# Chunk-to-chunk state recurrence: the state product accumulated in PSUM on the fresh term, with the scaled copy moved from the vector engine to the scalar engine

A Trainium2 kernel in raw Bass, reviewed for correctness before it was run.

## The reference

~~~python
import jax, jax.numpy as jnp
from jax import lax
import numpy as np
D_MODEL = 2048
BATCH = 1
SEQ = 1024
DEPTH = 1
D_MIX = D_MODEL
HEAD_DIM = 64
RWKV_WIDTH = D_MIX // 2
RWKV_HEADS = RWKV_WIDTH // HEAD_DIM
DECAY_LORA = 64
ICLR_LORA = 64
ATTN_WIDTH = D_MIX - RWKV_WIDTH
ATTN_Q_HEADS = ATTN_WIDTH // HEAD_DIM
GQA_GROUP = 8
ATTN_KV_HEADS = ATTN_Q_HEADS // GQA_GROUP
KV_WIDTH = ATTN_KV_HEADS * HEAD_DIM
WINDOW = 128
BLOCK = 128
RMS_EPS = 1e-5
LNX_EPS = 64e-5
NEG_INF = -1e30
RWKV_COLS = 4 * RWKV_WIDTH + DECAY_LORA + ICLR_LORA
ATTN_COLS = 2 * ATTN_WIDTH + 2 * KV_WIDTH
IN_COLS = RWKV_COLS + ATTN_COLS
kernel_name = "hymba_rwkv7_swa_sink_alibi_block"
def rmsnorm(x, gain):
    xf = x.astype(jnp.float32)
    y = xf * lax.rsqrt(jnp.mean(xf * xf, axis=-1, keepdims=True) + RMS_EPS)
    return (y * gain.astype(jnp.float32)).astype(x.dtype)
def token_shift_lerp(p, mu):
    prev = jnp.pad(p[:, :-1], ((0, 0), (1, 0), (0, 0)))
    return p + (prev - p) * mu
def rwkv7_scan(r, decay, k, v, kk, a):
    B, T, H, N = r.shape
    b = kk * a
    xs = tuple(jnp.swapaxes(t, 0, 1) for t in (r, decay, k, v, kk, b))
    def step(S, inp):
        r_t, w_t, k_t, v_t, kk_t, b_t = inp
        sa = -jnp.einsum('bhvk,bhk->bhv', S, kk_t)
        S = S * w_t[:, :, None, :] + sa[..., None] * b_t[:, :, None, :] + v_t[..., None] * k_t[:, :, None, :]
        y = jnp.einsum('bhvk,bhk->bhv', S, r_t)
        return S, y
    S0 = jnp.zeros((B, H, N, N), jnp.float32)
    _, ys = lax.scan(step, S0, xs)
    return jnp.swapaxes(ys, 0, 1)
def rwkv7_group(p, mu, w0, w_up, a0, a_up, k_k, k_a, r_k, lnx_gain, lnx_bias):
    B, T, _ = p.shape
    H, N = RWKV_HEADS, HEAD_DIM
    p = token_shift_lerp(p, mu)
    cuts = [RWKV_WIDTH, 2 * RWKV_WIDTH, 3 * RWKV_WIDTH, 3 * RWKV_WIDTH + DECAY_LORA,
            3 * RWKV_WIDTH + DECAY_LORA + ICLR_LORA]
    r, k, v, wd, ad, g = jnp.split(p, cuts, axis=-1)
    w_log = -jax.nn.softplus(-(w0 + jnp.tanh(wd) @ w_up)) - 0.5
    decay = jnp.exp(-jnp.exp(w_log))
    a = jax.nn.sigmoid(a0 + ad @ a_up)
    kk = (k * k_k).reshape(B, T, H, N)
    kk = kk / jnp.maximum(jnp.linalg.norm(kk, axis=-1, keepdims=True), 1e-12)
    k = k * (1.0 + (a - 1.0) * k_a)
    rh, kh, vh = (t.reshape(B, T, H, N) for t in (r, k, v))
    y = rwkv7_scan(rh, decay.reshape(B, T, H, N), kh, vh, kk, a.reshape(B, T, H, N))
    mean = jnp.mean(y, axis=-1, keepdims=True)
    var = jnp.mean(jnp.square(y - mean), axis=-1, keepdims=True)
    y = ((y - mean) * lax.rsqrt(var + LNX_EPS)).reshape(B, T, RWKV_WIDTH) * lnx_gain + lnx_bias
    bonus = jnp.sum(rh * kh * r_k, axis=-1, keepdims=True) * vh
    y = y + bonus.reshape(B, T, RWKV_WIDTH)
    return y * jax.nn.silu(g)
def alibi_slopes(n_heads):
    h = jnp.arange(1, n_heads + 1, dtype=jnp.float32)
    return jnp.exp2(-8.0 * h / n_heads)
def swa_sink_alibi_group(p, sinks):
    B, T, _ = p.shape
    nb = T // BLOCK
    cuts = [ATTN_WIDTH, ATTN_WIDTH + KV_WIDTH, ATTN_WIDTH + 2 * KV_WIDTH]
    q, k, v, g = jnp.split(p, cuts, axis=-1)
    qb = q.reshape(B, nb, BLOCK, ATTN_KV_HEADS, GQA_GROUP, HEAD_DIM)
    def band(t):
        tb = t.reshape(B, nb, BLOCK, ATTN_KV_HEADS, HEAD_DIM)
        prev = jnp.concatenate([jnp.zeros_like(tb[:, :1]), tb[:, :-1]], axis=1)
        return jnp.concatenate([prev, tb], axis=2)
    kw, vw = band(k), band(v)
    s = jnp.einsum('bnqhgd,bnkhd->bnhgqk', qb, kw) * (HEAD_DIM ** -0.5)
    qi = jnp.arange(BLOCK)[:, None]
    kj = jnp.arange(2 * BLOCK)[None, :]
    dist = BLOCK + qi - kj
    blk = jnp.arange(nb)[:, None, None]
    valid = (dist >= 0) & (dist < WINDOW) & ((blk - 1) * BLOCK + kj[None] >= 0)
    slopes = alibi_slopes(ATTN_Q_HEADS).reshape(ATTN_KV_HEADS, GQA_GROUP)
    s = s - slopes[:, :, None, None] * dist.astype(jnp.float32)
    s = jnp.where(valid[None, :, None, None], s, NEG_INF)
    sink = jnp.broadcast_to(sinks.reshape(ATTN_KV_HEADS, GQA_GROUP)[None, None, :, :, None, None],
                            s.shape[:-1] + (1,))
    prob = jax.nn.softmax(jnp.concatenate([s, sink], axis=-1), axis=-1)[..., :-1]
    o = jnp.einsum('bnhgqk,bnkhd->bnqhgd', prob, vw).reshape(B, T, ATTN_WIDTH)
    return o * jax.nn.silu(g)
def setup_inputs(seed: int = 0) -> dict:
    key = jax.random.key(seed)
    ks = jax.random.split(key, 20)
    f32 = jnp.float32
    L = DEPTH
    x = jax.random.normal(ks[0], (BATCH, SEQ, D_MODEL), f32)
    norm_gain = 1.0 + 0.05 * jax.random.normal(ks[1], (L, D_MODEL), f32)
    w_in = jax.random.normal(ks[2], (L, D_MODEL, IN_COLS), f32) * D_MODEL ** -0.5
    mu_rwkv = jax.random.uniform(ks[3], (L, RWKV_COLS), f32)
    w0 = jax.random.uniform(ks[4], (L, RWKV_WIDTH), f32, minval=-4.0, maxval=1.0)
    w_up = jax.random.normal(ks[5], (L, DECAY_LORA, RWKV_WIDTH), f32) * 0.5 * DECAY_LORA ** -0.5
    a0 = 0.5 * jax.random.normal(ks[6], (L, RWKV_WIDTH), f32)
    a_up = jax.random.normal(ks[7], (L, ICLR_LORA, RWKV_WIDTH), f32) * 0.5 * ICLR_LORA ** -0.5
    k_k = 0.85 + 0.05 * jax.random.normal(ks[8], (L, RWKV_WIDTH), f32)
    k_a = 1.0 + 0.05 * jax.random.normal(ks[9], (L, RWKV_WIDTH), f32)
    r_k = -0.04 + 0.02 * jax.random.normal(ks[10], (L, RWKV_HEADS, HEAD_DIM), f32)
    lnx_gain = 1.0 + 0.05 * jax.random.normal(ks[11], (L, RWKV_WIDTH), f32)
    lnx_bias = 0.01 * jax.random.normal(ks[12], (L, RWKV_WIDTH), f32)
    attn_sinks = 0.5 * jax.random.normal(ks[13], (L, ATTN_Q_HEADS), f32)
    w_out = jax.random.normal(ks[14], (L, D_MIX, D_MODEL), f32) * D_MIX ** -0.5
    final_gain = 1.0 + 0.05 * jax.random.normal(ks[15], (D_MODEL,), f32)
    return {"x": x, "norm_gain": norm_gain, "w_in": w_in, "mu_rwkv": mu_rwkv, "w0": w0,
            "w_up": w_up, "a0": a0, "a_up": a_up, "k_k": k_k, "k_a": k_a, "r_k": r_k,
            "lnx_gain": lnx_gain, "lnx_bias": lnx_bias, "attn_sinks": attn_sinks,
            "w_out": w_out, "final_gain": final_gain}
def reference(x, norm_gain, w_in, mu_rwkv, w0, w_up, a0, a_up, k_k, k_a, r_k,
              lnx_gain, lnx_bias, attn_sinks, w_out, final_gain):
    f32 = jnp.float32
    for l in range(DEPTH):
        h = rmsnorm(x, norm_gain[l])
        proj = (h @ w_in[l]).astype(f32)
        p_rwkv, p_attn = proj[..., :RWKV_COLS], proj[..., RWKV_COLS:]
        y_rwkv = rwkv7_group(p_rwkv, mu_rwkv[l].astype(f32), w0[l].astype(f32),
                             w_up[l].astype(f32), a0[l].astype(f32), a_up[l].astype(f32),
                             k_k[l].astype(f32), k_a[l].astype(f32), r_k[l].astype(f32),
                             lnx_gain[l].astype(f32), lnx_bias[l].astype(f32))
        y_attn = swa_sink_alibi_group(p_attn, attn_sinks[l].astype(f32))
        mix = jnp.concatenate([y_rwkv, y_attn], axis=-1).astype(x.dtype)
        x = x + mix @ w_out[l]
    return rmsnorm(x, final_gain)
_drawn_inputs = setup_inputs
def setup_inputs(seed=0):
    import zlib
    import numpy as np
    out = dict(_drawn_inputs(seed))
    spreads = {}
    factors = {'w_up': 4.345,
     'k_k': 32.098,
     'k_a': 3.496,
     'r_k': 4.218,
     'lnx_gain': 3.563,
     'lnx_bias': 26.272,
     'attn_sinks': 6.888}
    for name, (base, spread) in spreads.items():
        noise = np.random.default_rng([zlib.crc32(name.encode()), seed]).standard_normal(out[name].shape)
        drawn = base * np.exp(spread * noise) if base else spread * noise
        out[name] = __import__('jax').numpy.asarray(drawn.astype(out[name].dtype))
    for name, factor in factors.items():
        out[name] = (out[name] * factor).astype(out[name].dtype)
    return out
~~~

## The kernel before

This version passed the check below.

Parts that the change does not touch are left out, as marked.

~~~python
import math
from contextlib import ExitStack
import concourse.bass as bass
import numpy as np
from concourse import mybir
F32 = mybir.dt.float32
F32R = mybir.dt.float32r
U8 = mybir.dt.uint8
ALU = mybir.AluOpType
ACT = mybir.ActivationFunctionType
AX = mybir.AxisListType.X
P = 128
T = 1024
D = 2048
KC = D // P
HD = 64
PAIRS = 8
HEADS = 2 * PAIRS
LORA = 64
RW = PAIRS * P
AW = PAIRS * P
KVW = 2 * HD
RWKV_COLS = 4 * RW + 2 * LORA
TILES = (RWKV_COLS + 2 * AW + 2 * KVW) // P
C = 64
BT = 128
SUB = 16
HALF = T // 2
NB = HALF // BT
NCH = HALF // C
BH = 2 * NB
QK = KC // 4
DECAY = math.exp(-0.5)
RMS_EPS = 1e-5
LNX_EPS = 64e-5
PRE = 3
PER = 6
SPAN = 4 * PER
INTERVALS = 2 * PAIRS
# ... lines 40 to 42 left out
SEQS = OUT1 + KC
QUARTERS = 4 * SEQS
FIRST = (0, H1, OUT0, OUT1)
RAW, SPLIT, STAGE, SECOND = 3, 5, 5, 3
TAIL = 38
K_T, V_T, Q_T, GA_T, R_T, G_T = range(6)
PAR = ["mu_r", "mu_k", "mu_v", "mu_g", "w0", "a0", "k_k", "k_a", "r_k", "gain", "bias"]
NPAR = len(PAR)
CONSTS = {}
# ... lines 52 to 56 left out
CONST_COLS = _at
# ... lines 58 to 84 left out
TURNS = ((0, 0), (1, 1), (0, 1), (1, 0))
def many(ap, n):
    return ap.unsqueeze(1).broadcast_to([ap.shape[0], n, ap.shape[1]])
def program(nc, io, scr):
    with ExitStack() as ctx:
        def sb(name, shape, dt=F32):
            return ctx.enter_context(nc.sbuf_tensor(name, shape, dt))
        def sem(name):
            return ctx.enter_context(nc.semaphore(name))
# ... lines 94 to 105 left out
        raw = sb("raw", [P, HALF + 1])
        decay = sb("decay", [P, NCH, C + 1])
        lora = sb("lora", [P, HALF])
        rms = [sb(f"rms{i}", [P, HALF]) for i in range(2)]
# ... lines 110 to 112 left out
        inv2 = sb("inv2", [P, BH])
        pc = sb("pc", [P, 2, NCH])
        eps = sb("eps", [P, 2])
        sinks = sb("sinks", [P, HEADS])
# ... lines 117 to 139 left out
        zs = sb("zs", [P, BH, C])
        wr = sb("wr", [P, BH, C])
        score = sb("score", [P, 4, 2 * BT])
        pt = sb("pt", [P, 2, HALF])
        state = sb("state", [P, PAIRS, HD])
        states = sb("states", [P, NCH + 1, HD])
        sub_ident = sb("sub_ident", [BH * 8, SUB, SUB])
        y = ym[:].rearrange("p (b h) d -> p b h d", h=2)
        ysq = zs
        hs = wr[:].rearrange("p (b h) d -> p b h d", h=2)
        mt = score[:].rearrange("p f (m k) -> p (f m) k", m=2)
        gt = pt[:, 0].rearrange("p (b c t) -> p b c t", b=NB, c=2)
        fresh = pt[:, 1].rearrange("p (m d) -> p m d", d=HD)
        sub_l = x32[0:BH * 8, 0:4].rearrange("p f (a t) -> p (f a) t", t=SUB)
        sub_t = x32[0:BH * 8, 4:8].rearrange("p f t -> p (f t)")
        sub_x = xt[0:BH * 8].rearrange("p (x f) (a t) -> p x (f a) t", x=2, t=SUB)
        sq = [a, s1]
        stage = [[own_stage[0][:], own_stage[1][:], own_stage[2][:], k, sw]] * 3
        kw_f = kw[:].rearrange("p v t -> p (v t)")
        stage.append([own_stage[0][:], own_stage[1][:], own_stage[2][:], kw_f[:, 0:HALF], kw_f[:, HALF:2 * HALF]])
        second = [z[:].rearrange("p m d -> p (m d)") for z in (wr, kkt, zs)]
        second_sq = [score[:, 0:2].rearrange("p f t -> p (f t)"), score[:, 2:4].rearrange("p f t -> p (f t)")]
        sq_sum = pt[:, 0]
        c_sq = [kb[:].rearrange("p b s t -> p (b s t)")[:, i * HALF:(i + 1) * HALF] for i in range(2)]
        c_acc = v
# ... lines 165 to 167 left out
        xn = [[work[:, i] for i in range(8)] + [late[:, i] for i in range(8)],
              flat + [q[:], sa[:], gs[:], bs[:], score_f[:, 0], score_f[:, 1],
                      pt[:, 0], pt[:, 1]]]
        psum = ctx.enter_context(nc.psum_tensor("psum", [P, 8, HALF], F32))
        par1_landed, consts_landed, par_landed = sem("par1_landed"), sem("consts_landed"), sem("par_landed")
# ... lines 173 to 190 left out
        a_full, a_read = sem("a_full"), sem("a_read")
        t_full, t_read = sem("t_full"), sem("t_read")
        l_out, l_in, sub_done, x_out, x_back = (sem("l_out"), sem("l_in"), sem("sub_done"), sem("x_out"),
                                                sem("x_back"))
        s_full, s_read, negmax = sem("s_full"), sem("s_read"), sem("negmax")
        p_ready, p_norm = sem("p_ready"), sem("p_norm")
        pt_full, pt_read = sem("pt_full"), sem("pt_read")
        o_full, mixa_ready, mixa_stored = sem("o_full"), sem("mixa_ready"), sem("mixa_stored")
        z_full, z_read = sem("z_full"), sem("z_read")
        lev_full, lev_read = sem("lev_full"), sem("lev_read")
        u_full, u_read, wr_read = sem("u_full"), sem("u_read"), sem("wr_read")
        mg_full, mt_zero, mt_ready, gt_ready = sem("mg_full"), sem("mt_zero"), sem("mt_ready"), sem("gt_ready")
        n_full, fresh_ready, h_full, h_read = sem("n_full"), sem("fresh_ready"), sem("h_full"), sem("h_read")
        state_full, state_new = sem("state_full"), sem("state_new")
        y_full, y_read = sem("y_full"), sem("y_read")
        y_centred, y_squared, y_var, y_root, y_norm = (sem("y_centred"), sem("y_squared"), sem("y_var"),
                                                       sem("y_root"), sem("y_norm"))
        yt_full, yt_read, mix_ready, mix_stored = sem("yt_full"), sem("yt_read"), sem("mix_ready"), sem("mix_stored")
        xin_landed = [sem(f"xin_landed{i}") for i in range(2)]
        c_squared, c_summed, mean_done, c_rooted = (sem("c_squared"), sem("c_summed"), sem("mean_done"),
                                                    sem("c_rooted"))
        c_rms, c_gained = sem("c_rms"), sem("c_gained")
        scaled, scaled_pool, out_stored = sem("scaled"), sem("scaled_pool"), sem("out_stored")
        steps, pool_steps = sem("steps"), sem("pool_steps")
        inited, pool_inited = sem("inited"), sem("pool_inited")
        apart = sem("apart")
        BY_POOL = 5
        def const(name):
            return cst[:, slice(*CONSTS[name])]
        def p(n, name):
            at = PAR.index(name)
            return par[:, n, at:at + 1]
        def current(gq):
            return [(j, gq - base(j)) for j in range(INTERVALS + 1) if 0 <= gq - base(j) < TAIL]
        def chunk_group(gq):
# ... lines 226 to 230 left out
        with nc.Block() as block:
            @block.sync
            def _(sp):
                def load_w(gq):
                    if gq >= RAW:
                        sp.wait_ge(w_ready, gq - RAW + 1)
                    s, part_ = divmod(gq, 4)
                    src = io["w_in"][s % H1, part_] if s < OUT0 else io["w_out"][(s - OUT0) % KC, part_]
                    sp.dma_start(w_raw[gq % RAW][:], src).then_inc(w_landed[gq % RAW], 16)
                def load_x(ph, c):
                    x = 16 * ph + c
                    if x >= STAGE:
                        sp.wait_ge(x_ready, x - STAGE + 1)
                    if ph == 0 and c >= STAGE:
                        sp.wait_ge(x_squared, c - STAGE + 1)
                    if ph == 1 or ph == 2:
# ... lines 247 to 250 left out
                    if ph < 2:
                        src = io["x_t"][c, :, cols]
                    else:
                        if c < PAIRS:
                            sp.wait_ge(mix_stored, 16 * (PAIRS * (ph - 2) + c + 1))
# ... lines 256 to 315 left out
                def store(h, t):
                    if h == 1 and t < BY_POOL:
                        sp.wait_ge(scaled_pool, t + 1)
                    else:
                        sp.wait_ge(scaled, KC * h + t + 1 - (BY_POOL if h else 0))
                    sp.dma_start(io["out"][t, :, h * HALF:(h + 1) * HALF], xn[h][t]).then_inc(out_stored, 16)
                sp.dma_start(par1[:], io["par1"]).then_inc(par1_landed, 16)
# ... lines 323 to 433 left out
            def _(act):
                def copy(dst, src, scale=1.0):
                    return nc.scalar.activation(dst, src, ACT.Copy, scale=scale)
                def high(gq):
                    act.wait_ge(w_landed[gq % RAW], 16 * (gq // RAW + 1))
                    if gq >= SPLIT:
                        act.wait_ge(w_used, gq - SPLIT + 1)
                    copy(w_hi[gq % SPLIT][:], w_raw[gq % RAW][:]).then_inc(w_high, 1)
                def slices(ph, group):
                    if ph:
                        act.wait_ge(w_used, 4 * (FIRST[ph] - 1) + group + 1)
                    for c in range(4 * group, 4 * group + 4):
                        x = 16 * ph + c
                        act.wait_ge(x_landed[x % STAGE], 16 * (x // STAGE + 1))
                        scale = par1[:, c:c + 1] if ph < 2 else 1.0
                        copy(x_hi[:, c], stage[ph][x % STAGE], scale).then_inc(x_high, 1)
                        if ph == 0:
                            if c >= 2:
# ... lines 452 to 506 left out
                def turned_p(i, rnd):
                    act.wait_ge(pt_full, 2 * i + rnd + 1)
                    act.wait_ge(o_full, 2 * i + rnd)
                    copy(pt[:, 0], psum[:, 4])
                    copy(pt[:, 1], psum[:, 5]).then_inc(pt_read, 1)
                def recurrence(i, at):
                    if at == 3:
                        act.wait_ge(t_full, 4 * i + 1)
                        for m in range(2):
                            act.wait_ge(t_full, 4 * i + m + 1)
                            copy(late[:, 4 + m], psum[:, 6 + m]).then_inc(t_read, 1)
                        act.wait_ge(t_full, 4 * i + 3)
                        for c in range(2):
                            ins = copy(late[vs_rows(c), 6 + c], psum[vs_rows(c), 2])
                        ins.then_inc(t_read, 1)
                        act.wait_ge(t_full, 4 * i + 4)
                        for hh in range(2):
                            rows = head_rows(hh)
                            ins = copy(kkt[rows].rearrange("p m d -> p (m d)"), psum[rows, 4 + hh])
                        ins.then_inc(t_read, 1)
                    if at == 6:
                        for c in range(2):
                            act.wait_ge(z_full, i + 1)
                            ins = copy(zs[:, NB * c:NB * (c + 1)].rearrange("p b d -> p (b d)"),
                                       psum[:, 4 + c, 0:NB * C], -1.0)
                        ins.then_inc(z_read, 1)
# ... lines 533 to 540 left out
                    if at == 18:
                        act.wait_ge(u_full, 2 * i + 1)
                        for c, hh in TURNS:
                            us = us_rows(c)
                            ins = copy(uv[us, c, :, hh], psum[us, 4 + hh, 0:NB * C].rearrange("p (b d) -> p b d", b=NB))
                        ins.then_inc(u_read, 1)
                    if at == 19:
                        act.wait_ge(h_full, i + 1)
                        copy(wr[:].rearrange("p m d -> p (m d)"), psum[:, 7]).then_inc(h_read, 1)
                    if at == 25:
                        act.wait_ge(y_centred, i + 1)
                        nc.scalar.activation(ysq[:], ym[:], ACT.Square).then_inc(y_squared, 1)
                    if at == 27:
                        act.wait_ge(y_var, i + 1)
                        nc.scalar.activation(stat[:, 1], stat[:, 1], ACT.Sqrt, bias=eps[:, 1:2], scale=1.0 / HD
                                             ).then_inc(y_root, 1)
                def square(u):
                    h, t = divmod(u, KC)
                    act.wait_ge(tile_read, OUT0 + u + 1)
                    if u >= 2:
                        act.wait_ge(c_summed, u - 1)
                    nc.scalar.activation(c_sq[u % 2], xn[h][t], ACT.Square).then_inc(c_squared, 1)
                    if h == 1 and t < BY_POOL:
                        act.wait_ge(c_squared, u + 1)
                        copy(xn[1][t], xn[1][t], fgain[:, t:t + 1]).then_inc(c_gained, 1)
                def root(h):
                    act.wait_ge(mean_done, h + 1)
                    act.wait_ge(scaled, KC * h)
                    nc.scalar.activation(rms[0][:], psum[:, 2], ACT.Sqrt, bias=eps[:, 0:1]).then_inc(c_rooted, 1)
                act.wait_ge(inited, 1)
                act.wait_ge(par1_landed, 16)
                for part_ in range(4):
                    high(part_)
                    slices(0, part_)
                act.wait_ge(fgain_landed, 16)
                for gq in range(QUARTERS):
                    if gq + 4 < QUARTERS:
                        high(gq + 4)
                    cg = chunk_group(gq)
                    if cg:
                        slices(*cg)
                    prepare(gq)
                    for j, at in current(gq):
                        if j >= 1:
                            recurrence(j - 1, at)
                        if j < INTERVALS:
                            channels(j, at)
                    u = gq // 4 - OUT0 - 1
                    if u >= 0 and gq % 4 == 1:
                        square(u)
                    if gq == 4 * OUT1 + 5:
# ... lines 592 to 595 left out
            def _(dve):
# ... lines 597 to 605 left out
                def slices(ph, group):
                    for c in range(4 * group, 4 * group + 4):
# ... lines 608 to 610 left out
                        if ph < 2:
                            ins = nc.vector.scalar_tensor_tensor(x_lo[:, c], src, par1[:, c:c + 1], hi,
                                                                 ALU.mult, ALU.subtract)
                        else:
                            ins = nc.vector.tensor_tensor(x_lo[:, c], src, hi, ALU.subtract)
                        ins.then_inc(x_ready, 1)
                def read_tile(s, dst, scale=None):
                    dve.wait_ge(w_used, 4 * s + 4)
                    if scale is None:
                        then(nc.vector.tensor_tensor(dst, psum[:, s % 2], rms[s // H1][:], ALU.mult))
                    else:
                        then(nc.vector.scalar_tensor_tensor(dst, psum[:, s % 2], scale, rms[s // H1][:],
                                                            ALU.mult, ALU.mult))
                    dve.sem_inc(tile_read, 1)
                def evicted(s, h, col):
# ... lines 626 to 628 left out
                    if h == 0:
                        nc.vector.tensor_copy(carry[:, col:col + 1], raw[:, HALF:HALF + 1])
                def shift(dst, mu):
                    then(nc.vector.tensor_tensor(dst, raw[:, 0:HALF], raw[:, 1:HALF + 1], ALU.subtract))
                    then(nc.vector.scalar_tensor_tensor(dst, dst, mu, raw[:, 1:HALF + 1], ALU.mult, ALU.add))
                def shifted(s, h, col, dst, mu):
                    evicted(s, h, col)
                    shift(dst, mu)
# ... lines 637 to 758 left out
                def softmax_scores(i, rnd):
# ... lines 760 to 763 left out
                    for hh in range(2):
                        slope = 2.0 ** (-8.0 * (2 * n + hh + 1) / HEADS)
                        for bb in range(2):
                            dist = const("dist0" if h == 0 and rnd == 0 and bb == 0 else "dist")
                            ins = nc.vector.scalar_tensor_tensor(
                                score[:, 2 * bb + hh], dist, -slope, psum[:, 6 + hh, bb * 2 * BT:(bb + 1) * 2 * BT],
                                ALU.mult, ALU.add)
                    then(ins)
                    dve.sem_inc(s_read, 1)
# ... lines 773 to 783 left out
                def softmax_norm(i, rnd):
                    dve.wait_ge(p_ready, 2 * i + rnd + 1)
                    then(nc.vector.tensor_tensor(part[:], top[:, 2], top[:, 3], ALU.add))
                    then(nc.vector.reciprocal(part[:], part[:]))
                    for x in range(4):
# ... lines 789 to 796 left out
                def level(i, lev):
# ... lines 798 to 800 left out
                    for x in range(2):
                        part_ = psum[:, (6, 6, 6, 4, 6)[lev] + x, 0:NB * C].rearrange("p (b t) -> p b t", b=NB)
                        if lev in (0, 3):
                            mask = const("m16" if lev == 0 else "m32")
                            ins = nc.vector.tensor_tensor(ym[:, NB * x:NB * (x + 1)], part_, many(mask, NB), ALU.mult)
                        elif lev == 2:
                            ins = nc.vector.tensor_tensor(x32[:, x::2], x16[:, x::2], part_, ALU.subtract)
                        else:
                            old = x16_t if lev == 1 else xt
                            rows = head_rows(x)
                            for c in range(2):
                                at = slice(NB * c, NB * (c + 1))
                                ins = nc.vector.tensor_tensor(xt[rows, at], old[rows, at], part_[us_rows(c)],
                                                              ALU.subtract)
                    then(ins)
                    dve.sem_inc(lev_read, 1)
                def transition(i):
                    j = i % 2
                    dve.wait_ge(mg_full, i + 1)
                    dve.wait_ge(mt_zero, i + 1)
                    for c in range(2):
                        for hh in range(2):
                            rows = slice(hh * HD, (hh + 1) * HD)
                            ins = nc.vector.tensor_tensor(
                                mt[rows, c::2, rows], many(const("ident")[rows, rows], NB),
                                psum[rows, 4 + c, 0:NB * HD].rearrange("p (b t) -> p b t", b=NB), ALU.subtract)
                    then(ins)
                    dve.sem_inc(mt_ready, 1)
                    dve.wait_ge(n_full, i + 1)
                    then(nc.vector.tensor_tensor(fresh, psum[:, 6].rearrange("p (m d) -> p m d", d=HD),
                                                 pc[:, j].unsqueeze(2).broadcast_to([P, NCH, HD]), ALU.mult))
                    dve.sem_inc(fresh_ready, 1)
                    for c in range(2):
                        ins = nc.vector.tensor_tensor(
                            gt[:, :, c], qr[:, :, 3 * c],
                            psum[:, 4 + c, NB * HD:2 * NB * HD].rearrange("p (b t) -> p b t", b=NB), ALU.subtract)
                    then(ins)
                    dve.sem_inc(gt_ready, 1)
                def chain(i, m):
                    n = i % PAIRS
                    dve.wait_ge(state_full, NCH * i + m + 1)
                    dst = states[:, m + 1] if m < NCH - 1 else state[:, n]
                    then(nc.vector.scalar_tensor_tensor(dst, psum[:, 7, 0:HD], pc[:, i % 2, m:m + 1], fresh[:, m],
                                                        ALU.mult, ALU.add))
                    dve.sem_inc(state_new, 1)
                def recurrence(i, at):
                    if at == 0:
                        masked(i, 0)
                    if at == 1:
                        masked(i, 1)
                    if at == 5:
                        softmax_scores(i, 0)
                    if at == 6:
                        softmax_top(i, 0)
                    if at == 8:
                        softmax_norm(i, 0)
                    if at == 9:
# ... lines 858 to 872 left out
                    if at == 17:
                        level(i, 4)
                        then(nc.vector.tensor_copy(states[:, 0], state[:, i % PAIRS]))
                    if at == 18:
                        dve.wait_ge(u_full, 2 * i + 2)
                        for hh in range(2):
                            ins = nc.vector.tensor_copy(wr[:, hh::2],
                                                        psum[:, 6 + hh, 0:NB * C].rearrange("p (b d) -> p b d", b=NB))
                        then(ins)
                        dve.sem_inc(wr_read, 1)
                    if at == 19:
                        transition(i)
                    if 21 <= at < 25:
                        chain(i, 2 * (at - 21) + 1)
                    if 20 <= at < 24:
                        chain(i, 2 * (at - 20))
                    if at == 24:
                        dve.wait_ge(y_full, i + 1)
                        dve.wait_ge(h_read, i + 1)
                        for hh in range(2):
                            ins = nc.vector.tensor_tensor(
                                y[:, :, hh], psum[:, 4 + hh, 0:NB * HD].rearrange("p (b d) -> p b d", b=NB),
                                hs[:, :, hh], ALU.add)
                        then(ins)
                        dve.sem_inc(y_read, 1)
                    if at == 25:
                        spread = [P, BH, HD]
                        then(nc.vector.tensor_reduce(stat[:, 0], ym[:], AX, ALU.add))
                        then(nc.vector.tensor_scalar(stat[:, 0], stat[:, 0], -1.0 / HD, None, ALU.mult))
                        then(nc.vector.tensor_tensor(ym[:], ym[:], stat[:, 0].unsqueeze(2).broadcast_to(spread),
                                                     ALU.add))
                        dve.sem_inc(y_centred, 1)
                    if at == 26:
                        dve.wait_ge(y_squared, i + 1)
                        then(nc.vector.tensor_reduce(stat[:, 1], ysq[:], AX, ALU.add))
                        dve.sem_inc(y_var, 1)
                    if at == 27:
                        spread = [P, BH, HD]
                        dve.wait_ge(y_root, i + 1)
                        then(nc.vector.reciprocal(stat[:, 1], stat[:, 1]))
                        then(nc.vector.tensor_tensor(ym[:], ym[:], stat[:, 1].unsqueeze(2).broadcast_to(spread),
                                                     ALU.mult))
                        dve.sem_inc(y_norm, 1)
                    if at == 32:
# ... lines 917 to 919 left out
                        dve.sem_inc(yt_read, 1)
                        then(nc.vector.tensor_tensor(mix, mix, bs[:], ALU.add))
                        dve.sem_inc(mix_ready, 1)
                def add(u):
                    h, t = divmod(u, KC)
                    dve.wait_ge(w_used, 4 * (OUT0 + u) + 4)
                    dve.wait_ge(xin_landed[u % 2], 16 * (u // 2 + 1))
                    if u == KC:
                        dve.wait_ge(mix_stored, 16 * INTERVALS)
                    nc.vector.tensor_tensor(xn[h][t], psum[:, (OUT0 + u) % 2], x_in[u % 2], ALU.add
                                            ).then_inc(tile_read, 1)
                def invert(h):
# ... lines 932 to 979 left out
            def _(pe):
                def turn(dst, src):
                    return nc.tensor.transpose(dst, src, const("ident"))
                def quarter(gq, between):
# ... lines 984 to 987 left out
                    for kk in range(QK):
# ... lines 989 to 1000 left out
                        if s == 0:
                            if c == 0:
                                pe.wait_ge(consts_landed, 16)
                            pe.wait_ge(x_squared, c + 1)
                            nc.tensor.matmul(psum[:, 2], const("mean"), sq[c % 2], start=(c == 0), stop=(c == KC - 1)
                                             ).then_inc(sq_used, 1)
                def channels(j, at):
                    if at == 2:
# ... lines 1009 to 1016 left out
                        for x in range(2):
                            rows = slice(x * LORA, (x + 1) * LORA)
                            nc.tensor.matmul(psum[:, 2 + x], lora_up[j % 2][rows, :], lora[rows, :],
                                             start=True, stop=True).then_inc(lora_done, 1)
                    if at == 4 and j % PAIRS == 0:
                        h = j // PAIRS
                        pe.wait_ge(va_raw, h + 1)
# ... lines 1024 to 1027 left out
                    if at == 10:
# ... lines 1029 to 1032 left out
                        for b in range(NB):
                            mm = nc.tensor.matmul(psum[:, 2, 2 * b:2 * b + 2], s1[:, b * P:(b + 1) * P],
                                                  const("head_of"), start=True, stop=True)
                        mm.then_inc(norm_done, 1)
                    if at == 12:
# ... lines 1038 to 1040 left out
                            pe.wait_ge(va_read, j // PAIRS + 1)
                        for b in range(NB):
                            mm = turn(psum[:, 3, b * P:(b + 1) * P], grow[:, b * P:(b + 1) * P])
                        mm.then_inc(norm_done, 1)
                    if at == 24:
                        pe.wait_ge(rkr_ready, j + 1)
                        pe.wait_ge(kk_read, j + 1)
                        nc.tensor.matmul(psum[:, 3], const("same_head"), s1, start=True, stop=True
                                         ).then_inc(bonus_done, 1)
                def products(i, half):
                    if half == 0:
                        pe.wait_ge(rkr_ready, i + 1)
                        pe.wait_ge(fresh_ready, i)
                        pe.wait_ge(state_new, NCH * i)
                    else:
                        pe.wait_ge(y_read, i)
                    for bb in range(2):
                        b = 2 * half + bb
                        for c in range(2):
                            for hh in range(2):
                                rows = slice(hh * HD, (hh + 1) * HD)
                                dst = psum[:, (6, 4)[half] + hh, (2 * bb + c) * P:(2 * bb + c + 1) * P]
                                mm = nc.tensor.matmul(
                                    dst.rearrange("p (x t) -> p x t", t=C),
                                    kb[rows, b, 2 * c:2 * c + 2].rearrange("p s t -> p (s t)"),
                                    qr[rows, b, c::2], start=True, stop=True)
                    mm.then_inc(a_full, 1)
                def turns(i):
# ... lines 1069 to 1080 left out
                    for m in range(BH):
                        c, b = divmod(m, NB)
                        for hh in range(2):
                            rows = head_rows(hh)
                            mm = nc.tensor.matmul(psum[rows, 4 + hh, m * C:(m + 1) * C], qr[rows, b, 2 - c],
                                                  const("ident")[rows, rows], start=True, stop=True,
                                                  skip_group_check=True)
                    mm.then_inc(t_full, 1)
                def scores(i, rnd):
                    h, n = divmod(i, PAIRS)
                    if rnd == 0:
                        pe.wait_ge(t_read, 4 * i + 2)
                    else:
                        pe.wait_ge(s_read, 2 * i + 1)
                    for bb in range(2):
                        b = 2 * rnd + bb
                        at = h * HALF + b * BT
                        for hh in range(2):
                            rows = slice(hh * HD, (hh + 1) * HD)
                            mm = nc.tensor.matmul(psum[:, 6 + hh, bb * 2 * BT:(bb + 1) * 2 * BT],
                                                  q[rows, b * BT:(b + 1) * BT], kw[rows, n // 4, at:at + 2 * BT],
                                                  start=True, stop=True)
                    mm.then_inc(s_full, 1)
                def turn_p(i, rnd):
# ... lines 1105 to 1143 left out
                def recurrence(i, at):
# ... lines 1145 to 1184 left out
                    if at == 19:
                        pe.wait_ge(u_read, i + 1)
                        pe.wait_ge(wr_read, i + 1)
                        for b in range(NB):
                            for hh in range(2):
                                rows = slice(hh * HD, (hh + 1) * HD)
                                for c in range(2):
                                    us = us_rows(c)
                                    nc.tensor.matmul(psum[rows, 4 + c, b * HD:(b + 1) * HD], wr[us, 2 * b + hh],
                                                     kbt[us, b, c, rows], start=True, stop=True,
                                                     skip_group_check=True)
                                    mm = nc.tensor.matmul(
                                        psum[rows, 4 + c, (NB + b) * HD:(NB + b + 1) * HD], wr[us, 2 * b + hh],
                                        am[us, b, hh, c, c], start=True, stop=True, skip_group_check=True)
                        mm.then_inc(mg_full, 1)
                        for b in range(NB):
                            for c in range(2):
                                for hh in range(2):
                                    rows = slice(hh * HD, (hh + 1) * HD)
                                    mm = nc.tensor.matmul(psum[rows, 6, (2 * b + c) * HD:(2 * b + c + 1) * HD],
                                                          kbt[:, b, c, rows], uv[:, c, b, hh],
                                                          start=True, stop=True, skip_group_check=True)
                        mm.then_inc(n_full, 1)
                        for b in range(NB):
                            for hh in range(2):
                                for c in range(2):
                                    mm = nc.tensor.matmul(psum[vs_rows(c), 7, (2 * b + hh) * HD:(2 * b + hh + 1) * HD],
                                                          am[:, b, hh, c, c], uv[:, c, b, hh],
                                                          start=True, stop=True, skip_group_check=True)
                        mm.then_inc(h_full, 1)
                    if 21 <= at < 25:
                        chain(i, 2 * (at - 21) + 1)
                    if at == 24:
                        pe.wait_ge(gt_ready, i + 1)
                        for b in range(NB):
                            for c in range(2):
                                for hh in range(2):
                                    rows = slice(hh * HD, (hh + 1) * HD)
                                    mm = nc.tensor.matmul(psum[vs_rows(c), 4 + hh, b * HD:(b + 1) * HD],
                                                          gt[rows, b, c], states[rows, 2 * b + c],
                                                          start=True, stop=True, skip_group_check=True)
                        mm.then_inc(y_full, 1)
                    if at == 29:
                        pe.wait_ge(y_norm, i + 1)
                        if i != PAIRS - 2 and i < INTERVALS - 1:
                            pe.wait_ge(t_read, 4 * i + 7)
                        if i < INTERVALS - 2 and i != PAIRS - 2:
                            pe.wait_ge(sigma_w, i + 3)
                        for b in range(NB):
                            mm = turn(psum[:, 2, b * P:(b + 1) * P], ym[:, 2 * b:2 * b + 2].rearrange("p m d -> p (m d)"))
                        mm.then_inc(yt_full, 1)
                def chain(i, m):
                    if m == 0:
                        pe.wait_ge(mt_ready, i + 1)
                        pe.wait_ge(h_read, i + 1)
                        pe.wait_ge(fresh_ready, i + 1)
                    else:
                        pe.wait_ge(state_new, NCH * i + m)
                    nc.tensor.matmul(psum[:, 7, 0:HD], mt[:, m], states[:, m], start=True, stop=True
                                     ).then_inc(state_full, 1)
                for gq in range(QUARTERS):
                    for j, at in current(gq):
                        if j >= 1:
                            recurrence(j - 1, at)
                        if j < INTERVALS:
                            channels(j, at)
                    if gq == 31:
                        pe.wait_ge(sq_added, KC)
                        nc.tensor.matmul(psum[:, 4], const("mean"), sq_sum, start=True, stop=True).then_inc(ms_done, 1)
                    if gq == 4 * OUT1 + 4:
                        pe.wait_ge(c_summed, KC)
                        nc.tensor.matmul(psum[:, 2], const("mean"), c_acc[:], start=True, stop=True
                                         ).then_inc(mean_done, 1)
                    def between():
                        for j, at in current(gq):
                            if j >= 1 and 20 <= at < 24:
                                chain(j - 1, 2 * (at - 20))
                            if j >= 1 and at == 0:
                                products(j - 1, 0)
                    quarter(gq, between)
                pe.wait_ge(c_summed, 2 * KC)
                nc.tensor.matmul(psum[:, 2], const("mean"), c_acc[:], start=True, stop=True).then_inc(mean_done, 1)
SCRATCH = {
    "MIX": (KC, P, T),
# ... lines 1269 to 1302 left out
def kernel(**inputs):
# ... lines 1304 to 1307 left out
    io = {name: nc.dram_tensor(f"in_{name}", arrays[f"in_{name}"].shape, F32, kind="ExternalInput").ap()
          for name in (n[3:] for n in arrays)}
    scr = {name: nc.dram_tensor(f"scratch_{name}", shape, F32).ap() for name, shape in SCRATCH.items()}
    io["out"] = nc.dram_tensor("out", (KC, P, T), F32, kind="ExternalOutput").ap()
# ... lines 1312 to 1315 left out
~~~

## The change

The recurrence used to evacuate the fresh term to SBUF, scaled by `pc`, and then combine it on the vector engine with each chunk's `mt` product. The change leaves the fresh term in PSUM bank 6 and lets TensorE add `mt[:, m]` times `states[:, m]` onto the matching 64 columns. A single scalar-engine copy scaled by `pc` then produces the next state. This removes the `fresh` buffer, two semaphores and nine vector instructions per interval, and takes load off the busy vector engine.

~~~diff
--- before.py
+++ after.py
@@ -148,9 +148,8 @@
         ysq = zs
         hs = wr[:].rearrange("p (b h) d -> p b h d", h=2)
         mt = score[:].rearrange("p f (m k) -> p (f m) k", m=2)
         gt = pt[:, 0].rearrange("p (b c t) -> p b c t", b=NB, c=2)
-        fresh = pt[:, 1].rearrange("p (m d) -> p m d", d=HD)
         sub_l = x32[0:BH * 8, 0:4].rearrange("p f (a t) -> p (f a) t", t=SUB)
         sub_t = x32[0:BH * 8, 4:8].rearrange("p f t -> p (f t)")
         sub_x = xt[0:BH * 8].rearrange("p (x f) (a t) -> p x (f a) t", x=2, t=SUB)
         sq = [a, s1]
@@ -199,9 +198,9 @@
         z_full, z_read = sem("z_full"), sem("z_read")
         lev_full, lev_read = sem("lev_full"), sem("lev_read")
         u_full, u_read, wr_read = sem("u_full"), sem("u_read"), sem("wr_read")
         mg_full, mt_zero, mt_ready, gt_ready = sem("mg_full"), sem("mt_zero"), sem("mt_ready"), sem("gt_ready")
-        n_full, fresh_ready, h_full, h_read = sem("n_full"), sem("fresh_ready"), sem("h_full"), sem("h_read")
+        h_full, h_read = sem("h_full"), sem("h_read")
         state_full, state_new = sem("state_full"), sem("state_new")
         y_full, y_read = sem("y_full"), sem("y_read")
         y_centred, y_squared, y_var, y_root, y_norm = (sem("y_centred"), sem("y_squared"), sem("y_var"),
                                                        sem("y_root"), sem("y_norm"))
@@ -553,8 +552,12 @@
                     if at == 27:
                         act.wait_ge(y_var, i + 1)
                         nc.scalar.activation(stat[:, 1], stat[:, 1], ACT.Sqrt, bias=eps[:, 1:2], scale=1.0 / HD
                                              ).then_inc(y_root, 1)
+                def chain(i, m):
+                    act.wait_ge(state_full, NCH * i + m + 1)
+                    dst = states[:, m + 1] if m < NCH - 1 else state[:, i % PAIRS]
+                    copy(dst, psum[:, 6, m * HD:(m + 1) * HD], pc[:, i % 2, m:m + 1]).then_inc(state_new, 1)
                 def square(u):
                     h, t = divmod(u, KC)
                     act.wait_ge(tile_read, OUT0 + u + 1)
                     if u >= 2:
@@ -573,10 +576,16 @@
                     high(part_)
                     slices(0, part_)
                 act.wait_ge(fgain_landed, 16)
                 for gq in range(QUARTERS):
+                    for j, at in current(gq):
+                        if j >= 1 and 21 <= at < 25:
+                            chain(j - 1, 2 * (at - 21) + 1)
                     if gq + 4 < QUARTERS:
                         high(gq + 4)
+                    for j, at in current(gq):
+                        if j >= 1 and 20 <= at < 24:
+                            chain(j - 1, 2 * (at - 20))
                     cg = chunk_group(gq)
                     if cg:
                         slices(*cg)
                     prepare(gq)
@@ -814,9 +823,8 @@
                                                               ALU.subtract)
                     then(ins)
                     dve.sem_inc(lev_read, 1)
                 def transition(i):
-                    j = i % 2
                     dve.wait_ge(mg_full, i + 1)
                     dve.wait_ge(mt_zero, i + 1)
                     for c in range(2):
                         for hh in range(2):
@@ -825,25 +833,14 @@
                                 mt[rows, c::2, rows], many(const("ident")[rows, rows], NB),
                                 psum[rows, 4 + c, 0:NB * HD].rearrange("p (b t) -> p b t", b=NB), ALU.subtract)
                     then(ins)
                     dve.sem_inc(mt_ready, 1)
-                    dve.wait_ge(n_full, i + 1)
-                    then(nc.vector.tensor_tensor(fresh, psum[:, 6].rearrange("p (m d) -> p m d", d=HD),
-                                                 pc[:, j].unsqueeze(2).broadcast_to([P, NCH, HD]), ALU.mult))
-                    dve.sem_inc(fresh_ready, 1)
                     for c in range(2):
                         ins = nc.vector.tensor_tensor(
                             gt[:, :, c], qr[:, :, 3 * c],
                             psum[:, 4 + c, NB * HD:2 * NB * HD].rearrange("p (b t) -> p b t", b=NB), ALU.subtract)
                     then(ins)
                     dve.sem_inc(gt_ready, 1)
-                def chain(i, m):
-                    n = i % PAIRS
-                    dve.wait_ge(state_full, NCH * i + m + 1)
-                    dst = states[:, m + 1] if m < NCH - 1 else state[:, n]
-                    then(nc.vector.scalar_tensor_tensor(dst, psum[:, 7, 0:HD], pc[:, i % 2, m:m + 1], fresh[:, m],
-                                                        ALU.mult, ALU.add))
-                    dve.sem_inc(state_new, 1)
                 def recurrence(i, at):
                     if at == 0:
                         masked(i, 0)
                     if at == 1:
@@ -881,12 +878,8 @@
                         then(ins)
                         dve.sem_inc(wr_read, 1)
                     if at == 19:
                         transition(i)
-                    if 21 <= at < 25:
-                        chain(i, 2 * (at - 21) + 1)
-                    if 20 <= at < 24:
-                        chain(i, 2 * (at - 20))
                     if at == 24:
                         dve.wait_ge(y_full, i + 1)
                         dve.wait_ge(h_read, i + 1)
                         for hh in range(2):
@@ -1049,9 +1042,9 @@
                                          ).then_inc(bonus_done, 1)
                 def products(i, half):
                     if half == 0:
                         pe.wait_ge(rkr_ready, i + 1)
-                        pe.wait_ge(fresh_ready, i)
+                        pe.wait_ge(h_read, i)
                         pe.wait_ge(state_new, NCH * i)
                     else:
                         pe.wait_ge(y_read, i)
                     for bb in range(2):
@@ -1203,9 +1196,8 @@
                                     rows = slice(hh * HD, (hh + 1) * HD)
                                     mm = nc.tensor.matmul(psum[rows, 6, (2 * b + c) * HD:(2 * b + c + 1) * HD],
                                                           kbt[:, b, c, rows], uv[:, c, b, hh],
                                                           start=True, stop=True, skip_group_check=True)
-                        mm.then_inc(n_full, 1)
                         for b in range(NB):
                             for hh in range(2):
                                 for c in range(2):
                                     mm = nc.tensor.matmul(psum[vs_rows(c), 7, (2 * b + hh) * HD:(2 * b + hh + 1) * HD],
@@ -1235,14 +1227,12 @@
                         mm.then_inc(yt_full, 1)
                 def chain(i, m):
                     if m == 0:
                         pe.wait_ge(mt_ready, i + 1)
-                        pe.wait_ge(h_read, i + 1)
-                        pe.wait_ge(fresh_ready, i + 1)
                     else:
                         pe.wait_ge(state_new, NCH * i + m)
-                    nc.tensor.matmul(psum[:, 7, 0:HD], mt[:, m], states[:, m], start=True, stop=True
-                                     ).then_inc(state_full, 1)
+                    nc.tensor.matmul(psum[:, 6, m * HD:(m + 1) * HD], mt[:, m], states[:, m], start=False, stop=True,
+                                     skip_group_check=True).then_inc(state_full, 1)
                 for gq in range(QUARTERS):
                     for j, at in current(gq):
                         if j >= 1:
                             recurrence(j - 1, at)
~~~

## The check

The check is the build for the chip, then a run in the instruction-level simulator with its race detector on. The run must end, and the outputs must be finite and agree with the reference within bounds. The ways it can end:

A. it passes
B. a data race: two accesses to the same memory (SBUF, PSUM or DRAM) that nothing orders, a PSUM bank conflict among them
C. a semaphore race: a wait that different increments can meet, or an increment or clear that is not ordered with a wait and can change what the wait sees
D. deadlock or hang: instructions wait on each other for ever, whether the build finds the cycle, the simulator stops, or the run times out
E. NaN or inf turns up in an output or on the way
F. wrong values: finite, but they differ from the reference by more than the check allows
G. a read of memory that was never written or still holds another tile's data, or an access out of bounds
H. the build refuses the kernel: no space, an operand or instruction that the hardware rules do not allow, or a check of the builder such as low-precision accumulation
I. the chip stops the program with an error

## The review, before the run

**Least trusted: accumulation in bank 6.** The `at == 19` block writes the fresh term with 16 matmuls into `psum[rows, 6, (2 * b + c) * HD:(2 * b + c + 1) * HD]`, each `start=True`. `chain` then adds with `start=False` into `psum[:, 6, m * HD:(m + 1) * HD]`.

The Trainium skill's PSUM page says a starting matmul clears the written-bits of the whole 2 KiB bank, on every quadrant it writes. It clears bits, not data. A non-starting matmul adds only where the bit is set and overwrites elsewhere.

One bank is 512 fp32 columns, which is exactly the 8 × 64 columns here. Trace rows 0:64 (quadrants 0 and 1):
- b=0, c=0 sets the bits of columns 0:64.
- b=0, c=1 clears the bank's bits on those quadrants and sets 64:128.
- This repeats up to b=3, c=1, after which only columns 448:512 are set.

Rows 64:128 go the same way with hh=1.

So chain m=0 finds columns 0:64 clear and overwrites the fresh term. Chains 1 to 6 do the same, and only m=7 adds. Non-starting matmuls set bits only in their own columns, so nothing repairs this.

With a zero initial state, as the reference has, `states[1..7]` stay zero and the interval's final state is `pc * N_7`. The inter-chunk part of y, `gt` times `states`, is lost in the first half and mostly wrong in the second. The slowest decays are near 0.99 per step, about one half over a 64-step chunk, so the missing part is large. All of it is finite.

`skip_group_check=True` on the chain matmul silences the group check and does not change the bits. The old code was immune because its chain used `start=True` into bank 7 and added the fresh term on the vector engine.

**Bank ordering.**
- The chain is serial: matmul, `state_full`, scalar copy, `state_new`, next matmul.
- Fresh-term matmuls and chain 0 are both on TensorE, in order.
- The bank 7 copy that raises `h_read` no longer meets the chain. `products` now waits `h_read >= i` and `state_new >= NCH * i` before rewriting banks 6 and 7.
- DVE in `transition` reads only banks 4 and 5.

**Counts.** There are 8 `state_full` and 8 `state_new` increments per interval. Waits are `NCH * i + m + 1` on the scalar engine and `NCH * i + m` on TensorE. They match over 16 intervals.

**SBUF hazards.**
- `state` is now written by the scalar engine and read by DVE at 17. `state_new` gates `products`, whose results DVE consumes at steps 0 and 1, so the read is ordered. In the other direction, `wr_read` follows the DVE copy and gates TensorE at 19.
- `states[:, m + 1]` is rewritten after a `state_full` that follows the previous interval's y matmuls on TensorE.
- y at 24 reads `states[7]` after chain 7 has waited for it.
- `pc` has a new reader on another engine. Its writer is not shown, but the same chain through `state_new` probably orders the rewrite two intervals later. A small race risk stays.

**Deadlock.** Even chains run on TensorE in `between` and odd ones in `recurrence`. The scalar engine takes odd, `high(gq + 4)`, even, in matching order. `high(gq + 4)` waits on TensorE only for `w_used >= gq`. The even chain now precedes `slices`, which would hang only if quarter gq needed slices issued in that same trip. The wait in `slices` suggests they are issued some quarters ahead.

**Legality.** A per-partition `scale` on a Copy is already used in `slices`. The output is fp32 to SBUF. No leftover use of `n_full`, `fresh_ready` or `fresh` is visible.

Chances: A 12%, B 5%, C 1%, D 4%, E 1%, F 73%, G 1%, H 2%, I 1%.

Forecast: F

## The result

The version gave wrong values.

~~~text
output 0 (1, 1024, 2048): relative error 3.176e-01 (under 2e-2 is asked for); farthest at (0, 832, 855): -1.3047456741333008 for 3.1414241790771484
~~~

## The repair

A later version passed the same check. Against the failing version:

~~~diff
--- before.py
+++ after.py
@@ -1190,19 +1190,20 @@
                                         psum[rows, 4 + c, (NB + b) * HD:(NB + b + 1) * HD], wr[us, 2 * b + hh],
                                         am[us, b, hh, c, c], start=True, stop=True, skip_group_check=True)
                         mm.then_inc(mg_full, 1)
                         for b in range(NB):
                             for c in range(2):
                                 for hh in range(2):
                                     rows = slice(hh * HD, (hh + 1) * HD)
                                     mm = nc.tensor.matmul(psum[rows, 6, (2 * b + c) * HD:(2 * b + c + 1) * HD],
                                                           kbt[:, b, c, rows], uv[:, c, b, hh],
-                                                          start=True, stop=True, skip_group_check=True)
+                                                          start=(b == 0 and c == 0), stop=False,
+                                                          skip_group_check=True)
                         for b in range(NB):
                             for hh in range(2):
                                 for c in range(2):
                                     mm = nc.tensor.matmul(psum[vs_rows(c), 7, (2 * b + hh) * HD:(2 * b + hh + 1) * HD],
                                                           am[:, b, hh, c, c], uv[:, c, b, hh],
                                                           start=True, stop=True, skip_group_check=True)
                         mm.then_inc(h_full, 1)
                     if 21 <= at < 25:
                         chain(i, 2 * (at - 21) + 1)
~~~

## Why

**The fault.** The change turns the eight state products into accumulating matmuls, but leaves the matmuls that lay down the term they add to as separate starting groups in one bank, eight in each half of the partitions.

The fresh term at `at == 19` is written into `psum[rows, 6, (2 * b + c) * HD:(2 * b + c + 1) * HD]` with `start=True` on every matmul. `chain` then writes `psum[:, 6, m * HD:(m + 1) * HD]` with `start=False`.

The PSUM page of the Trainium skill gives the rule. A starting matmul clears the written-bits over the whole 2 KiB bank, on each 32-partition quadrant it writes, and leaves the data alone. A non-starting matmul adds where the bit is set and overwrites where it is clear.

**The arithmetic.** One bank holds 512 fp32 columns, and the eight pieces of 64 columns fill it. Rows 0:64 (hh = 0) are two quadrants, and rows 64:128 (hh = 1) are the other two. In each half:

- b = 0, c = 0 sets the bits of columns 0:64.
- b = 0, c = 1 clears the bank's bits on those quadrants, then sets 64:128.
- After b = 3, c = 1 only columns 448:512 are marked.

Chains m = 0 to 6 therefore overwrite the fresh term, and only m = 7 adds to it. In SBUF, `states[m + 1]` becomes `pc` times the `mt` product alone for m up to 6.

With the reference's zero initial state, `states[0]` to `states[7]` are all zero in the first half of the sequence. The state carried out is `pc` times the last chunk's fresh term. In the second half the chain starts from that state and again drops the fresh terms of chunks 0 to 6. `y` loses the matching inter-chunk part. Everything stays finite, so the first sign is the comparison: relative error 3.176e-01 against 2e-2.

The farthest point fits this. Token 832 is 512 + 5 × 64, the first token of chunk 5 in the second half. The state entering that chunk should hold the fresh terms of chunks 0 to 4 of that half, and holds none of them. This is consistent with the fault but does not prove it alone.

**The repair.** The effective part is `start=(b == 0 and c == 0)`. The loop over `hh` is innermost, so exactly two matmuls start, one per half of the partitions. Each clears stale bits over the bank on its own two quadrants. The other 14 find their columns clear, overwrite the old data and set their bits. All 512 columns are then marked on all quadrants when `chain` arrives, so its product is added. This cures the arithmetic; it does not silence a check.

`stop=False` is very probably neutral. The same page reports that the last-matmul flag has no observable effect on the hardware. The two were changed together, so `start` without `stop=False` is not run. `skip_group_check=True` stands in both versions and plays no part in the bits.

Nothing else in the change was altered: the scalar-engine `chain`, the removed `fresh` buffer and `n_full` and `fresh_ready` semaphores, and the new `h_read` wait in `products` all stand in the passing version.

**Not settled.** No run shows the PSUM bits or the states directly, and no run splits the 0.3176 between the two halves of the sequence.

## On a chip

It would do harm on a trn2 chip: the chain would overwrite seven of the eight fresh terms, and the kernel would end with wrong numbers and no error. This rests on the Trainium skill's PSUM page, which reports measurements that a second starting matmul clears the first group's bits in the same bank and quadrant, and that nothing is raised.

## The review in hindsight

The forecast was right in letter and cause. The deciding step was to count the bank instead of trusting the address ranges: "This repeats up to b=3, c=1, after which only columns 448:512 are set." The eight pieces have disjoint columns, so the code looks like eight clean groups. Only the bank-wide clearing of bits shows that each new `start=True` clears the bits that the one before it set on the same rows.

Following the consequence through `states` to a finite but large loss separated F from NaN or a race. The review also read `skip_group_check=True` correctly, as silencing the group check without changing the bits.

One estimate was loose: "The slowest decays are near 0.99 per step" uses the lower bound of `w0` alone and leaves out the `w_up` term, which the reference scales by 4.345. That term varies from token to token and can make a step decay more slowly or faster, so the figure of one half over a chunk is rough. The finding about the bits does not depend on it, and the run settled that the loss is large enough to fail.

The small race risk over `pc` and the small deadlock risk over the even chains did not materialise: the passing version keeps both arrangements.

## What to carry to other kernels

When a matmul is changed from `start=True` to `start=False`, list every earlier matmul into that bank and quadrant in issue order, and mark which columns still have their written-bit set when it runs. Disjoint columns do not separate groups, because a start clears the bits of the whole 2 KiB bank on the quadrants it writes. If several pieces of a bank are to be accumulated onto later, start only the first matmul in each set of quadrants and let the others overwrite columns whose bits are clear. Check also that the starts cover every quadrant the later pieces write, that the pieces use disjoint columns, and that no other start reaches the bank on those quadrants before the last accumulation.
